# A change to a kernel

A Trainium2 kernel in raw Bass. Each change is traced through the code before it is run; then its result is given, and at the end why.

## The inputs

From the reference program:

~~~python
D_MODEL = 1024
BATCH = 1
SEQ = 512
DEPTH = 2
GROUP_WIDTH = 256
MIX_WIDTH = 4 * GROUP_WIDTH
Q_BLOCK = 128
EPS = 1e-6
D_FF = 2816
A_HEADS = 4
A_HEAD_DIM = 64
IDX_HEADS = 8
IDX_DIM = 32
TOPK_MAX = 256
REL_BUCKETS = 32
REL_MAX_DIST = 128
B_HEADS = 4
B_KEY_DIM = 32
B_VAL_DIM = 64
B_GATE_RANK = 16
B_GATE_TAU = 16.0
B_CHUNK = 64
C_CHANNELS = 256
C_KERNEL = 31
D_HEADS = 4
D_Q_RANK = 256
D_KV_RANK = 128
D_NOPE = 64
D_ROPE = 32
D_V = 64
D_QK = D_NOPE + D_ROPE
ROPE_THETA = 10000.0
IN_WIDTHS = (
    A_HEADS * A_HEAD_DIM, A_HEADS * A_HEAD_DIM, A_HEADS * A_HEAD_DIM,
    IDX_HEADS * IDX_DIM, IDX_DIM, IDX_HEADS,
    B_HEADS * B_KEY_DIM, B_HEADS * B_KEY_DIM, B_HEADS * B_VAL_DIM,
    B_GATE_RANK, B_HEADS * B_VAL_DIM,
    2 * C_CHANNELS,
    D_Q_RANK, D_KV_RANK, D_ROPE,
)
IN_WIDTH = sum(IN_WIDTHS)
N_EVEN = (DEPTH + 1) // 2
N_ODD = DEPTH // 2
HEAD_DIM = 64
ATT_HEADS = D_MODEL // (2 * HEAD_DIM)
ATT_WIDTH = ATT_HEADS * HEAD_DIM
ATT_BLOCK = 128
def setup_inputs(seed=0):
    out = dict(first_inputs(seed))
    for name, value in second_inputs(seed + 1).items():
        if name != "x":
            out[name + "_2"] = value
    return out
def setup_inputs(seed=0):
    import zlib
    import numpy as np
    out = dict(_drawn_inputs(seed))
    spreads = {}
    factors = {'a_q_norm': 6.361,
     'a_k_norm': 6.045,
     'd_qa_norm': 6.422,
     'd_kva_norm': 2.993,
     'd_q_norm': 6.984,
     'd_k_norm': 7.126,
     's5_a_re_2': 200.0,
     'rg_conv_b_2': 4.158,
     'rg_b_r_2': 64.0,
     'rg_b_i_2': 42.476,
     's5_a_im_2': 56.68,
     's5_log_dt_2': 60.368,
     's5_b_re_2': 64.0,
     's5_b_im_2': 64.0,
     's5_c_re_2': 64.0,
     's5_c_im_2': 64.0}
    for name, (base, spread) in spreads.items():
        noise = np.random.default_rng([zlib.crc32(name.encode()), seed]).standard_normal(out[name].shape)
        drawn = base * np.exp(spread * noise) if base else spread * noise
        out[name] = __import__('jax').numpy.asarray(drawn.astype(out[name].dtype))
    for name, factor in factors.items():
        out[name] = (out[name] * factor).astype(out[name].dtype)
    return out
~~~

## The kernel

This version passes the check below. Parts that the changes do not touch are left out, as marked.

~~~python
import math
from itertools import count
import numpy as np
import concourse.bass as bass
from concourse import mybir
from contextlib import ExitStack
F32 = mybir.dt.float32
F32R = mybir.dt.float32r
I32 = mybir.dt.int32
ALU = mybir.AluOpType
ACT = mybir.ActivationFunctionType
AX = mybir.AxisListType
P = 128
SEQ = 512
TB = SEQ // P
# ... lines 16 to 26 left out
B_HEADS, B_KEY, B_VAL, B_CHUNK, B_RANK = 4, 32, 64, 64, 16
NCH = SEQ // B_CHUNK
TAPS = 31
D_HEADS, D_NOPE, D_ROPE, D_V = 4, 64, 32, 64
D_QK = D_NOPE + D_ROPE
E_HEADS, E_DIM, E_ROPE = 8, 64, 16
# ... lines 33 to 37 left out
LRU_TAPS = 4
BIAS_N = 640
# ... lines 40 to 57 left out
    half = D_ROPE // 2
# ... lines 59 to 123 left out
LAYER_ROWS = [("a_q_norm", 1), ("a_k_norm", 1), ("b_gate_bias", 1), ("b_out_norm", 1), ("c_dw_b", 2), ("c_norm", 2),
# ... lines 125 to 134 left out
RL, NRL = row_starts(LAYER_ROWS)
# ... lines 136 to 145 left out
IDX_UNITS = [(tb, h) for tb in (3, 2, 1) for h in range(IDX_HEADS)]
# ... lines 147 to 152 left out
MEAN_BANKS = (5, 6, 7, 4, 5, 6)
assert len(Z_IDX) == len(Z_LABELS) and sum(Z_IDX) == len(IDX_UNITS)
assert len(Z_TAPS) == len(Z_ROUNDS) == NZU and sum(Z_TAPS) == 2 * TAPS
Z_SEQ = []
# ... lines 157 to 165 left out
Z_POS = {t[2]: n for n, t in enumerate(Z_SEQ) if t[0] == "z"}
NZ = len(Z_SEQ)
NIDX = len(IDX_UNITS)
# ... lines 169 to 191 left out
        self.units, self.splits, self.results, self.ffns, self.slots = before
# ... lines 193 to 203 left out
STAGES, _before = {}, (0, 0, 0, 0, [0] * SLOTS)
# ... lines 205 to 208 left out
    STAGES[_n] = Stage(_before, _loads, _n[0] != "in", _ffn)
# ... lines 210 to 229 left out
Y_HYB, Y_EVEN, Y_ODD = [2, 3, 4, 5, 6, 7, 0, 1], [4, 5, 6, 7, 0, 1, 2, 3], list(range(KD))
# ... lines 231 to 236 left out
    def by(self, layer, k):
        return self.start + layer * self.per + k
# ... lines 239 to 241 left out
def program(nc, I, out):
    ctx = ExitStack()
    with ctx:
# ... lines 245 to 250 left out
        def sem(name, per=0, start=0):
            return Sem(ctx.enter_context(nc.semaphore(name)), per, start)
# ... lines 253 to 263 left out
        cur = sb("cur", [P, NRL])
        cur_dw = sb("cur_dw", [P, TAPS * 2])
        relb = sb("relb", [64, A_HEADS])
        hpad = sb("hpad", [P, 2, TAPS - 1 + SEQ])
        att_diag = sb("att_diag", [P, TB, B_HEADS, P])
        xn_more = sb("xn_more", [P, 2, SEQ])
# ... lines 270 to 276 stand in the diff
        w_lo = over("w_lo", [P, SLOTS, KD, P], "wring")
# ... lines 278 to 280 left out
        z_hi = over("z_hi", [P, KD, SEQ], "arena", Z_HI * SEQ * 4)
# ... lines 282 to 285 left out
        pb = [ctx.enter_context(nc.psum_tensor(f"bank{i}", [P, SEQ], F32)) for i in range(8)]
        bias_dram = nc.dram_tensor("bias_by_distance", [A_HEADS, BIAS_N], F32, kind="Internal")
        def C(name):
            a, w = CONST_COLS[name]
            if a >= CONST_W - PRO_W:
                a -= CONST_W - PRO_W
                return arena[:, 12:14, :].rearrange("p t c -> p (t c)")[:, a:a + w]
            return cst[:, a:a + w]
        def T(n):
            return arena[:, n, :]
        def W(n):
            return scratch[:, n, :]
        ident = C("ident")
# ... lines 299 to 301 left out
        gate = [W(9), W(10)]
        sg = arena[:, 44:46, :]
        t_iq, t_ik, t_aq, t_ak, t_av = [0, 1], 2, [3, 4], [5, 6], 7
        t_bq, t_bk, t_bv, t_br, t_ca, t_cg = 9, 10, 11, [13, 14], [15, 16], [17, 18]
        t_dcq, t_dckv, t_kpe, t_dv, t_dq, t_dk = [19, 20], 21, 22, 23, [25, 26, 27, 28], [29, 30, 31, 32]
# ... lines 307 to 323 stand in the diff
            return T(((11, 12, 21) if units is HYB_UNITS else (34, 35, 36))[u % 3])
        def pt_buf(units, u):
# ... lines 326 to 331 stand in the diff
        m8 = small[:, 32:40]
        nmax, psum_, rsum = small[:, 40:44], small[:, 44:48], small[:, 48:52]
        glast = small[:, 52:60]
# ... lines 335 to 393 left out
        unit_ps = sem("unit_ps")
# ... lines 395 to 403 left out
        z_ps = sem("z_ps", 1)
        idx_ps = sem("idx_ps", NIDX)
        z_sb = sem("z_sb", NZ)
        zsq = sem("zsq", 7)
        idx_acc = sem("idx_acc", NIDX)
# ... lines 409 to 413 left out
        smallw_in = sem("smallw_in", 16 * 2)
        gup_in = sem("gup_in", 16)
        hp_ready = sem("hp_ready", 2)
        conv = sem("conv", TAPS * 2)
        conv_sq = sem("conv_sq", 2)
# ... lines 419 to 425 stand in the diff
        g_b = sem("g_b", 7)
        g_exp = sem("g_exp", 5)
        b_qk = sem("b_qk", 3)
        b_kd = sem("b_kd", 1 + B_HEADS)
        kt_ps = sem("kt_ps", 1)
        kt_sb = sem("kt_sb", 1)
        u_ps = sem("u_ps", NCH - 1)
        u_msk = sem("u_msk", NCH - 1)
        s_ready = sem("s_ready", NCH - 1)
        at_ps = sem("at_ps", TB)
        at_sb = sem("at_sb", 2 * TB)
        o_ps = sem("o_ps", 2)
        o_sq = sem("o_sq", 2)
        on_ps = sem("on_ps", 2)
        on_ln = sem("on_ln", 2)
        on_r = sem("on_r", 2)
        o_n = sem("o_n", 2)
        y_b = sem("y_b", 2)
# ... lines 444 to 458 stand in the diff
        att_exp = sem("att_exp", 32)
# ... lines 460 to 523 left out
        D_UNITS = [("D", h, tb) for h in range(D_HEADS) for tb in range(TB)]
        A_UNITS = [("A", h, tb) for h in range(A_HEADS) for tb in range(TB)]
        HYB_UNITS = D_UNITS + A_UNITS
        BM = [u for u, (m, h, tb) in enumerate(HYB_UNITS) if m == "A" and tb > 0]
        block = ctx.enter_context(nc.Block())
        def sp_unit(sp, st, n, used=None):
# ... lines 530 to 534 left out
        def sp_ffn(sp, st, gate, up, down):
# ... lines 536 to 547 left out
            with sp.e.Fori(0, NF // SLOTS) as i:
                for n in range(SLOTS):
                    sp.e.wait_ge(unit_ps.h, u0 + SLOTS * i + (n + 1))
                    sp.e.dma_start(wunit[:, st.slot(n), :].unsqueeze(1), d[:, bass.ds(SLOTS * i + n, 1), :]).then_inc(u_in[st.slot(n)].h, 16)
# ... lines 552 to 558 stand in the diff
                label = Z_LABELS[n] if n < len(Z_LABELS) else "tok"
                if label == "tok":
                    k = 2 * (n - len(Z_LABELS))
                    for q, name in enumerate(("bv", "av")):
                        sp.e.dma_start(u.rearrange("p (k c) -> p k c", k=2)[:, :, q * 256:(q + 1) * 256],
                                       win[:, k:k + 2, WCOL[name]:WCOL[name] + 256]).then_inc(loaded, 16)
                elif label == "ik":
                    for r in range(P // IDX_DIM):
                        sp.e.dma_start(tiles[:, :, r * IDX_DIM:(r + 1) * IDX_DIM],
                                       win[:, :, WCOL["ik"]:WCOL["ik"] + IDX_DIM]).then_inc(loaded, 16)
                elif label == "misc":
                    for c, name, w in MISC:
                        sp.e.dma_start(tiles[:, :, c:c + w], win[:, :, WCOL[name]:WCOL[name] + w]).then_inc(loaded, 16)
                else:
# ... lines 573 to 578 stand in the diff
                u, loaded = sp_unit(sp, st, n, used)
                sp.e.dma_start(u, d[:, k, :]).then_inc(loaded, 16)
        def sp_even(sp):
            e = sp.e
            win = I["ev_w_in_2"][0].rearrange("(k p) n -> p k n", p=P)
# ... lines 584 to 657 left out
        def _(e):
# ... lines 659 to 673 left out
            for i, n in enumerate(("s5_a_re_2", "s5_a_im_2")):
                for q in range(2):
                    e.dma_start(rows[i * SSM_G:(i + 1) * SSM_G, 3, q * SSM_P:(q + 1) * SSM_P], I[n][0]).then_inc(rows_in.h, 16)
            e.dma_start(ldt[64:96, :], I["s5_log_dt_2"][0].unsqueeze(1)).then_inc(ldt_in.h, 16)
            for l in range(DEPTH):
# ... lines 679 to 689 stand in the diff
            sp.l = DEPTH
            sp_even(sp)
            sp_out(sp, STAGES["out", "even"], USE_ODD, I["ev_w_out_2"][0], Y_EVEN)
            sp_ffn(sp, STAGES["ffn", "even"], I["ffn_w_gate_2"][0], I["ffn_w_up_2"][0], I["ffn_w_down_2"][0])
            st = STAGES["in", "odd"]
            win = I["od_w_in_2"][0].rearrange("(k p) n -> p k n", p=P)
# ... lines 696 to 733 left out
        def pe_ffn(pe, st, n, order=tuple(range(KD))):
# ... lines 735 to 861 left out
        def pe_z_mean(pe, i):
            bank = pb[MEAN_BANKS[i]][:, :]
# ... lines 864 to 867 left out
            if i < 4:
                pe.e.wait_ge(zsq.h, zsq.by(pe.l, i + 1))
                nc.tensor.matmul(bank, C("blk64"), T(t_zsq[i]), start=True, stop=True).then_inc(mn_ps.h, 1)
            elif i == 4:
                pe.e.wait_ge(zsq.h, zsq.by(pe.l, 6))
                nc.tensor.matmul(bank, C("mean256"), T(t_zsq[4]), start=True, stop=False)
                nc.tensor.matmul(bank, C("mean256"), T(t_zsq[5]), start=False, stop=True).then_inc(mn_ps.h, 1)
# ... lines 875 to 970 stand in the diff
                if i < U:
# ... lines 972 to 1023 left out
        def hyb_v(m, h, b):
            t = t_dv if m == "D" else t_av
# ... lines 1026 to 1039 stand in the diff
            if u in BM:
                eng.e.wait_ge(att_bm.h, att_bm.by(eng.l, BM.index(u) + 1))
# ... lines 1042 to 1266 left out
        LN_EXP = "natural_log_exp_and_others"
# ... lines 1268 to 1272 left out
        def act_norm(act, n, st=None):
# ... lines 1274 to 1283 left out
        def act_late_norm(act, n, st, g, order=tuple(range(KD))):
# ... lines 1285 to 1311 left out
        def act_ffn(act, st, then=None):
# ... lines 1313 to 1335 left out
        def rstd(act, src, dst, ln, r, k):
            nc.scalar.activation(dst, src, ACT.Ln, bias=C("eps")[0:dst.shape[0], :]).then_inc(ln.h, 1)
            act.e.wait_ge(ln.h, ln.by(act.l, k))
            nc.scalar.activation(dst, dst, ACT.Exp, scale=-0.5).then_inc(r.h, 1)
# ... lines 1340 to 1351 left out
        def act_z(act, st):
# ... lines 1353 to 1356 left out
            for n, t in enumerate(Z_SEQ):
# ... lines 1358 to 1370 left out
                elif t[0] == "z":
# ... lines 1372 to 1381 left out
                    else:
                        f = {"br": ACT.Silu, "cg": ACT.Sigmoid}.get(label[:2], ACT.Copy)
                        scale = float(B_KEY ** -0.5) if label == "bq" else 1.0
# ... lines 1385 to 1390 left out
                    for i in Z_RSTD.get(label, ()):
                        act.e.wait_ge(mn_ps.h, mn_ps.by(act.l, i + 1))
                        if i == 5:
                            act.e.wait_ge(mn_x.h, mn_x.by(act.l, 1))
# ... lines 1395 to 1400 stand in the diff
                              for v in (t_bv, t_av)]
                    for tb in range(TB):
# ... lines 1403 to 1455 stand in the diff
                    if i >= 3:
                        act.e.wait_ge(att_t.h, att_t.by(act.l, i - 2))
                    c = i % 4
                    nc.scalar.activation(p_buf(units, i)[:, 0:N], pb[(0, 1, 4)[i % 3]][:, 0:N], ACT.Exp,
                                         bias=nmax[:, c:c + 1], accum_out=psum_[:, c:c + 1]).then_inc(att_exp.h, 1)
                u = i - 4
                if 0 <= u < U:
# ... lines 1463 to 1469 left out
                    nc.scalar.activation(o_buf(units, p)[:, a:a + 64], pb[6 + u % 2][:, a:a + 64], ACT.Identity,
                                         scale=rsum[:, u % 4:u % 4 + 1]).then_inc(att_on.h, 1)
# ... lines 1472 to 1637 left out
        def _(e):
# ... lines 1639 to 1668 left out
            for i, (dst, n) in enumerate(((col1, NR1), (col2, NR2), (col3, NR3), (s5col, 3 * SSM_G))):
                dst = dst[:, 0:3, :].rearrange("p a c -> p (a c)") if dst is s5col else dst[:, :]
                nc.scalar.activation(dst, pb[ROW_BANKS[i]][:, 0:n], ACT.Copy).then_inc(pro_sb.h, 1)
            for l in range(DEPTH):
# ... lines 1673 to 1676 left out
                act_ffn(act, STAGES["ffn1", l], STAGES["in", l])
# ... lines 1678 to 1684 stand in the diff
            def gain2(i):
# ... lines 1686 to 1706 left out
        def dve_norm(dve, n, g, st=None):
# ... lines 1708 to 1728 left out
        def dve_ffn(dve, st, n, then=None):
# ... lines 1730 to 1757 left out
        def dve_results(dve, st, take, then, g, order=tuple(range(KD))):
# ... lines 1759 to 1800 left out
        TOP_N = TOPK // 8
        def dve_top(dve, first, end):
            for nt in range(first, min(end, 3 * TOP_N)):
                tb, r = 3 - nt // TOP_N, nt % TOP_N
                if r:
                    dve.e.wait_ge(top_rep.h, top_rep.by(dve.l, nt))
                else:
                    dve.e.wait_ge(idx_mask.h, idx_mask.by(dve.l, 4 - tb))
                nc.vector.max(m8, score(tb)).then_inc(top_max.h, 1)
                dve.e.wait_ge(top_max.h, top_max.by(dve.l, nt + 1))
                nc.vector.match_replace(score(tb), m8, score(tb), SENTINEL).then_inc(top_rep.h, 1)
                if r == TOP_N - 1:
                    dve.e.wait_ge(top_rep.h, top_rep.by(dve.l, nt + 1))
                    nc.vector.tensor_scalar(score(tb), score(tb), 0.9 * SENTINEL, NEG, ALU.is_gt, ALU.mult).then_inc(top_done.h, 1)
# ... lines 1815 to 1850 left out
        def dve_z_norm(dve, which):
            for i in which:
# ... lines 1853 to 1855 left out
                col = RL[gc] + (1 if i == 5 else 0)
# ... lines 1857 to 1859 left out
        def dve_z(dve, st):
            ni = nc_ = nt = 0
            for n in range(2, NZU):
# ... lines 1863 to 1870 left out
                dve_z_norm(dve, Z_NORMED.get(n, ()))
# ... lines 1872 to 1929 stand in the diff
                    N = (units[i][2] + 1) * P
                    c = i % 4
                    dve.e.wait_ge(att_s.h, att_s.by(dve.l, i + 1))
                    nc.vector.tensor_reduce(nmax[:, c:c + 1], pb[(0, 1, 4)[i % 3]][:, 0:N], AX.X, ALU.max,
                                            negate=True).then_inc(att_max.h, 1)
                if 1 <= i < U + 1:
                    u = i - 1
                    c = u % 4
                    dve.e.wait_ge(att_exp.h, att_exp.by(dve.l, u + 1))
                    if u >= 4:
                        dve.e.wait_ge(att_on.h, att_on.by(dve.l, u - 3))
                    nc.vector.reciprocal(rsum[:, c:c + 1], psum_[:, c:c + 1]).then_inc(att_rs.h, 1)
                if i >= 2:
                    u = i - 2
                    N = (units[u][2] + 1) * P
                    dve.e.wait_ge(att_t.h, att_t.by(dve.l, u + 1))
# ... lines 1946 to 1951 stand in the diff
                    dve_units(dve, st, i - 15, i - 14)
                if i in (15, 23, 31):
                    n = 4 + (i - 15) // 8
                    y_copied(dve, n - 3)
                    split_chunk(dve, st, n, order[n])
            y_copied(dve, 4)
            split_chunk(dve, st, KD - 1, order[KD - 1])
            dve_units(dve, st, SLOTS, KD)
            dve_units(dve, then, 0, 2)
        def y_copied(dve, n):
            dve.e.wait_ge(y_att.h, y_att.by(dve.l, n))
        def dve_post(dve, m, st, gp, then=None, g=None):
# ... lines 1964 to 2272 left out
        def _(e):
# ... lines 2274 to 2284 left out
            for l in range(DEPTH):
# ... lines 2286 to 2294 left out
                ffn1, ffn2, z, o = [STAGES[n, l] for n in ("ffn1", "ffn2", "in", "out")]
# ... lines 2296 to 2300 left out
                dve_take(dve, ffn1, add_half)
# ... lines 2302 to 2308 stand in the diff
                    name = R1["ffn1_norm"] + (l + 1) * KD
                    dve_results(dve, ffn2, add_half, STAGES["ffn1", l + 1], lambda k: col1[:, name + k:name + k + 1])
                else:
                    dve_ffn(dve, ffn2, l * 3 + 2)
# ... lines 2313 to 2347 left out
        def pool_z(pool):
            for ct in range(2):
                pool.e.wait_ge(z_sb.h, z_sb.by(pool.l, max(Z_POS[f"ca{ct}"], Z_POS[f"cg{ct}"]) + 1))
                nc.gpsimd.tensor_tensor(hpad[:, ct, TAPS - 1:], T(t_ca[ct]), T(t_cg[ct]), ALU.mult).then_inc(hp_ready.h, 1)
        def pool_mixers(pool):
# ... lines 2353 to 2367 stand in the diff
                nc.gpsimd.tensor_tensor(y[:, 2 + pr, :], T(t_o[pr]), T(t_br[pr]), ALU.mult).then_inc(y_b.h, 1)
        def pool_attention(pool):
            for n, u in enumerate(BM):
                _, h, tb = HYB_UNITS[u]
# ... lines 2372 to 2450 left out
    I = {n[3:]: nc.dram_tensor(n, a.shape, mybir.dt.from_np(a.dtype), kind="ExternalInput").ap()
         for n, a in arrays.items()}
# ... lines 2453 to 2456 left out
~~~

## The check

Each version is built for the chip and then run in the instruction-level simulator with its race detector on. The run must end, and the outputs must be finite and agree with the reference within bounds. A version can fail by a data race, a semaphore race, a deadlock, NaN or inf, wrong values, a read of memory that it has not written, or a refusal by the build. The simulator fills memory that was never written with NaN and refuses most reads of bytes that still belong to an earlier tile.

## Change 1, to the kernel above

~~~diff
--- before.py
+++ after.py
@@ -270,7 +270,7 @@
         b_mn, b_la = xn_more[:, 0, :], xn_more[:, 1, :]
         small = sb("small", [P, 64])
         arena = sb("arena", [P, 46, SEQ])
-        w_uq = arena[:, 43:45, 0:384]
+        w_uq = arena[:, 29:31, 0:384]
         w_ukv = arena[:, 45, :]
         Z_HI = 36
         wunit = wring[:, :, :, :].rearrange("p s k c -> p (s k c)").rearrange("p (u c) -> p u c", u=SLOTS)
@@ -307,17 +307,18 @@
         t_gl, t_iw = 24, 45
         t_zsq = [25, 26, 27, 28, 29, 30, 31]
         t_zr = [32, 7, 8, 11, 12, 32]
-        t_hc, t_csq, t_cr = [15, 16], [17, 18], 19
+        t_hc, t_csq, t_cr = [15, 16], [17, 18], 37
         t_hraw, t_hsq, t_hr, t_hn = [0, 1], [2, 36], [37, 39], [40, 41]
-        t_ab, t_qe, t_kdt, t_um = 23, 38, 42, 9
-        t_o, t_osq, t_or = [10, 20], [17, 18], [2, 36]
+        t_ab, t_qe, t_kdt, t_um = 23, 44, 42, 9
+        t_o, t_osq, t_or = [10, 20], [39, 41], [2, 36]
         t_bm = [0, 1, 40]
         t_score = 33
         sc_at = {3: 0, 2: 512, 1: 896}
         scores = arena[:, 33:36, :].rearrange("p t c -> p (t c)")
-        w_e1, w_e1n, w_e2 = 4, 5, 6
+        w_e1, w_e1n, w_e2 = 8, 9, 10
         idx_r = [W(8), W(9), W(10), T(44)]
-        kdm = [W(7), W(8), W(9), W(10)]
+        kdm = [W(4), W(5), W(6), W(7)]
+        k_gain, k_rot = b_mn[64:96, :], b_la[64:96, :]
         def Sst(c):
             return scratch[:, (c - 1) // 2, ((c - 1) % 2) * 256:((c - 1) % 2) * 256 + 256]
         def p_buf(units, u):
@@ -326,6 +327,7 @@
             return T(((19, 22) if units is HYB_UNITS else (37, 39))[u % 2])
         def o_buf(units, p):
             return T(((17, 18) if units is HYB_UNITS else (18, 19))[p % 2])
+        b_values = arena[:, t_bv:t_bv + 2, :].rearrange("p t c -> p (t c)").rearrange("p (b c) -> p b c", b=TB)
         def score(tb):
             return scores[:, sc_at[tb]:sc_at[tb] + (tb + 1) * P]
         wA = small[:, 0:32]
@@ -419,7 +421,7 @@
         mn_ps = sem("mn_ps", 7)
         mn_ln = sem("mn_ln", 7)
         mn_r = sem("mn_r", 7)
-        mn_x = sem("mn_x", 9)
+        mn_x = sem("mn_x", 11)
         y_conv = sem("y_conv", 2)
         gate_log_ps = sem("gate_log_ps", 1)
         g_abs = sem("g_abs", 4)
@@ -444,15 +446,15 @@
         dv_ps = sem("dv_ps", 2)
         dv_sb = sem("dv_sb", 2)
         dh_ps = sem("dh_ps", 8)
-        dh_sq = sem("dh_sq", 8)
+        dh_sq = sem("dh_sq", 16)
         dn_ps = sem("dn_ps", 8)
         dn_ln = sem("dn_ln", 8)
         dn_r = sem("dn_r", 8)
         dn_x = sem("dn_x", 8)
-        dr_ps = sem("dr_ps", 8)
-        dr_s = sem("dr_s", 8)
-        dr_c = sem("dr_c", 8)
-        dh_ready = sem("dh_ready", 8)
+        dr_ps = sem("dr_ps", 5)
+        dr_s = sem("dr_s", 5)
+        dr_c = sem("dr_c", 4)
+        dh_ready = sem("dh_ready", 4)
         att_bm = sem("att_bm", 12)
         att_s = sem("att_s", 32)
         att_max = sem("att_max", 32)
@@ -552,7 +554,7 @@
             for k in range(NF // SLOTS * SLOTS, NF):
                 u, loaded = sp_unit(sp, st, 2 * NF + k)
                 sp.e.dma_start(u, d[:, k, :]).then_inc(loaded, 16)
-        def sp_z(sp, st, win):
+        def sp_z(sp, st, win, l):
             for n in range(NZU):
                 u, loaded = sp_unit(sp, st, n)
                 tiles = u.rearrange("p (k c) -> p k c", k=KD)
@@ -573,6 +575,10 @@
                     name, c = (label[:-1], int(label[-1])) if label[-1] in "01" else (label, 0)
                     a = WCOL[name] + c * P
                     sp.e.dma_start(tiles, win[:, :, a:a + P]).then_inc(loaded, 16)
+            sp.e.wait_ge(mn_ps.h, mn_ps.by(l, 5))
+            sp.e.wait_ge(z_ps.h, z_ps.by(l, 1))
+            sp.e.dma_start(w_uq, I["d_uq"][l].rearrange("(k p) n -> p k n", p=P)).then_inc(smallw_in.h, 16)
+            sp.e.dma_start(w_ukv, I["d_ukv"][l]).then_inc(smallw_in.h, 16)
         def sp_out(sp, st, used, w, order):
             d = w.rearrange("(j p) n -> p j n", p=P)
             for n, k in enumerate(order):
@@ -679,11 +685,7 @@
                 sp.l = l
                 sp_ffn(sp, STAGES["ffn1", l], I["ffn1_gate"][l], I["ffn1_up"][l], I["ffn1_down"][l])
                 e.dma_start(gup[:, :], I["b_gate_up"][l]).then_inc(gup_in.h, 16)
-                sp_z(sp, STAGES["in", l], I["w_in"][l].rearrange("(k p) n -> p k n", p=P))
-                sp.e.wait_ge(unit_ps.h, STAGES["out", l].units)
-                sp.e.wait_ge(idx_acc.h, idx_acc.by(sp.l, NIDX))
-                e.dma_start(w_uq, I["d_uq"][l].rearrange("(k p) n -> p k n", p=P)).then_inc(smallw_in.h, 16)
-                e.dma_start(w_ukv, I["d_ukv"][l]).then_inc(smallw_in.h, 16)
+                sp_z(sp, STAGES["in", l], I["w_in"][l].rearrange("(k p) n -> p k n", p=P), l)
                 sp_out(sp, STAGES["out", l], None, I["w_out"][l], Y_HYB)
                 sp_ffn(sp, STAGES["ffn2", l], I["ffn2_gate"][l], I["ffn2_up"][l],
                        I["ffn2_down"][l])
@@ -875,96 +877,102 @@
             else:
                 pe.e.wait_ge(zsq.h, zsq.by(pe.l, 7))
                 nc.tensor.matmul(bank, C("mean128"), T(t_zsq[6]), start=True, stop=True).then_inc(mn_ps.h, 1)
-        def pe_mixers(pe):
-            pe.e.wait_ge(z_sb.h, z_sb.by(pe.l, NZ))
-            pe.e.wait_ge(smallw_in.h, smallw_in.by(pe.l, 16 * 2))
+        def pe_values(pe):
             pe.e.wait_ge(mn_x.h, mn_x.by(pe.l, 7))
             for q in range(2):
                 for r in range(2):
                     tb = 2 * q + r
-                    mm = nc.tensor.matmul(pb[6 + q][:, r * 256:(r + 1) * 256], T(t_dckv)[:, tb * P:(tb + 1) * P],
+                    mm = nc.tensor.matmul(pb[4 + q][:, r * 256:(r + 1) * 256], T(t_dckv)[:, tb * P:(tb + 1) * P],
                                           w_ukv.rearrange("p (h t) -> p h t", h=D_HEADS)[:, :, D_NOPE:],
                                           start=True, stop=True)
                 mm.then_inc(dv_ps.h, 1)
-            for i in range(8 + 2):
+        def pe_chunk(pe, c):
+            r = 64 * (c % 2)
+            if c == 0:
+                pe.e.wait_ge(kt_sb.h, kt_sb.by(pe.l, 1))
+            if c >= 2:
+                pe.e.wait_ge(u_msk.h, u_msk.by(pe.l, c - 1))
+            nc.tensor.matmul(pb[6 + c % 2][:, 0:256], T(t_kdt)[r:r + 64, (c // 2) * P:(c // 2 + 1) * P],
+                             b_values[r:r + 64, c // 2, :], start=True, stop=True).then_inc(u_ps.h, 1)
+        def pe_inside(pe, tb):
+            if tb == 0:
+                pe.e.wait_ge(dv_sb.h, dv_sb.by(pe.l, 2))
+                pe.e.wait_ge(b_kd.h, b_kd.by(pe.l, 1 + B_HEADS))
+            if tb >= 2:
+                pe.e.wait_ge(at_sb.h, at_sb.by(pe.l, 2 * (tb - 1)))
+            for h in range(B_HEADS):
+                mm = nc.tensor.matmul(pb[4 + tb % 2][:, h * P:(h + 1) * P], kdm[h][:, tb * P:(tb + 1) * P],
+                                      W(w_e1)[:, tb * P:(tb + 1) * P], start=True, stop=True)
+            mm.then_inc(at_ps.h, 1)
+        def pe_mixers(pe):
+            pe.e.wait_ge(z_sb.h, z_sb.by(pe.l, NZ - 1))
+            pe.e.wait_ge(smallw_in.h, smallw_in.by(pe.l, 16 * 2))
+            pe.e.wait_ge(mn_x.h, mn_x.by(pe.l, 6))
+            for i in range(8 + 1):
                 if i < 8:
                     raw = pb[i % 2]
-                    if i == 1:
-                        pe.e.wait_ge(mn_ln.h, mn_ln.by(pe.l, 6))
                     if i >= 2:
-                        pe.e.wait_ge(dh_sq.h, dh_sq.by(pe.l, i - 1))
+                        pe.e.wait_ge(dh_sq.h, dh_sq.by(pe.l, 2 * (i - 1)))
                     h = i % 4
                     if i < 4:
                         for k in range(2):
                             mm = nc.tensor.matmul(raw[0:D_QK, :], w_uq[:, k, h * D_QK:(h + 1) * D_QK], T(t_dcq[k]),
                                                   start=(k == 0), stop=(k == 1))
                     else:
-                        nc.tensor.matmul(raw[0:D_NOPE, :], w_ukv[:, h * P:h * P + D_NOPE], T(t_dckv), start=True, stop=True)
-                        mm = nc.tensor.matmul(raw[64:96, :], ident[64:96, 64:96], T(t_kpe)[64:96, :], start=True, stop=True)
+                        mm = nc.tensor.matmul(raw[0:D_NOPE, :], w_ukv[:, h * P:h * P + D_NOPE], T(t_dckv), start=True, stop=True)
                     mm.then_inc(dh_ps.h, 1)
-                if 1 <= i < 9:
+                if i >= 1:
                     u = i - 1
-                    pe.e.wait_ge(dh_sq.h, dh_sq.by(pe.l, u + 1))
+                    pe.e.wait_ge(dh_sq.h, dh_sq.by(pe.l, 2 * u + 1))
                     if u >= 1:
                         pe.e.wait_ge(dn_ln.h, dn_ln.by(pe.l, u))
                     nc.tensor.matmul(pb[2][0:D_QK, :], C("mean96")[0:D_QK, :], T(t_hsq[u % 2])[0:D_QK, :],
                                      start=True, stop=True).then_inc(dn_ps.h, 1)
-                if i >= 2:
+                if i == 1:
+                    pe.e.wait_ge(mn_x.h, mn_x.by(pe.l, 8))
+                    nc.tensor.matmul(pb[3][64:96, :], C("rot96")[64:96, 64:96], k_gain, start=True, stop=True).then_inc(dr_ps.h, 1)
+                    pe.e.wait_ge(z_sb.h, z_sb.by(pe.l, NZ))
+                    pe.e.wait_ge(b_qk.h, b_qk.by(pe.l, 3))
+                    for tb in range(TB):
+                        mm = nc.tensor.transpose(pb[7][:, tb * P:(tb + 1) * P], W(w_e2)[:, tb * P:(tb + 1) * P], ident)
+                    mm.then_inc(kt_ps.h, 1)
+                if 2 <= i < 6:
                     u = i - 2
                     pe.e.wait_ge(dn_x.h, dn_x.by(pe.l, u + 1))
-                    if u >= 1:
-                        pe.e.wait_ge(dr_s.h, dr_s.by(pe.l, u))
+                    pe.e.wait_ge(dr_s.h, dr_s.by(pe.l, u + 1))
                     nc.tensor.matmul(pb[3][0:D_QK, :], C("rot96")[0:D_QK, :], T(t_hn[u % 2])[0:D_QK, :],
                                      start=True, stop=True).then_inc(dr_ps.h, 1)
-            pe.e.wait_ge(b_qk.h, b_qk.by(pe.l, 3))
-            pe.e.wait_ge(dv_sb.h, dv_sb.by(pe.l, 2))
-            for tb in range(TB):
-                mm = nc.tensor.transpose(pb[7][:, tb * P:(tb + 1) * P], W(w_e2)[:, tb * P:(tb + 1) * P], ident)
-            mm.then_inc(kt_ps.h, 1)
-            pe.e.wait_ge(kt_sb.h, kt_sb.by(pe.l, 1))
-            pe.e.wait_ge(dn_ln.h, dn_ln.by(pe.l, 8))
-            pe.e.wait_ge(dr_s.h, dr_s.by(pe.l, 8))
-            bv = arena[:, t_bv:t_bv + 2, :].rearrange("p t c -> p (t c)").rearrange("p (b c) -> p b c", b=TB)
-            for c in range(NCH - 1):
-                r = 64 * (c % 2)
-                if c >= 2:
-                    pe.e.wait_ge(u_msk.h, u_msk.by(pe.l, c - 1))
-                nc.tensor.matmul(pb[2 + c % 2][:, 0:256], T(t_kdt)[r:r + 64, (c // 2) * P:(c // 2 + 1) * P],
-                                 bv[r:r + 64, c // 2, :], start=True, stop=True).then_inc(u_ps.h, 1)
-            pe.e.wait_ge(conv_sq.h, conv_sq.by(pe.l, 2))
-            pe.e.wait_ge(dv_sb.h, dv_sb.by(pe.l, 1))
-            nc.tensor.matmul(pb[6][:, :], C("mean256"), T(t_csq[0]), start=True, stop=False)
-            nc.tensor.matmul(pb[6][:, :], C("mean256"), T(t_csq[1]), start=False, stop=True).then_inc(mn_ps.h, 1)
-            pe.e.wait_ge(b_kd.h, b_kd.by(pe.l, 1 + B_HEADS))
-            for tb in range(TB):
-                bank = pb[4 + tb % 2]
-                if tb >= 2:
-                    pe.e.wait_ge(at_sb.h, at_sb.by(pe.l, 2 * (tb - 1)))
-                for h in range(B_HEADS):
-                    mm = nc.tensor.matmul(bank[:, h * P:(h + 1) * P], kdm[h][:, tb * P:(tb + 1) * P],
-                                          W(w_e1)[:, tb * P:(tb + 1) * P], start=True, stop=True)
-                mm.then_inc(at_ps.h, 1)
-            pe.e.wait_ge(at_sb.h, at_sb.by(pe.l, 2 * TB))
-            pe.e.wait_ge(s_ready.h, s_ready.by(pe.l, NCH - 1))
-            pe.e.wait_ge(dh_sq.h, dh_sq.by(pe.l, 8))
+                if i == 2:
+                    pe_values(pe)
+                if i >= 2:
+                    pe_chunk(pe, i - 2)
+                if i >= 5:
+                    pe_inside(pe, i - 5)
+                if i == 6:
+                    pe.e.wait_ge(dr_s.h, dr_s.by(pe.l, 5))
+                    pe.e.wait_ge(conv_sq.h, conv_sq.by(pe.l, 2))
+                    nc.tensor.matmul(pb[3][:, :], C("mean256"), T(t_csq[0]), start=True, stop=False)
+                    nc.tensor.matmul(pb[3][:, :], C("mean256"), T(t_csq[1]), start=False, stop=True).then_inc(mn_ps.h, 1)
+            pe.e.wait_ge(dh_sq.h, dh_sq.by(pe.l, 16))
             for pr in range(2):
-                o = pb[pr]
-                for c in range(NCH):
-                    cols = slice(c * B_CHUNK, (c + 1) * B_CHUNK)
-                    half = slice(c % 2 * B_CHUNK, (c % 2 + 1) * B_CHUNK)
+                for tb in range(TB):
+                    pe.e.wait_ge(at_sb.h, at_sb.by(pe.l, 2 * (tb + 1)))
                     for q in range(2):
                         h = 2 * pr + q
-                        mm = nc.tensor.matmul(o[64 * q:64 * q + 64, cols], bv[:, c // 2, h * B_VAL:(h + 1) * B_VAL],
-                                              att_diag[:, c // 2, h, half], start=True, stop=(c == 0),
-                                              skip_group_check=True)
-                    if c:
-                        mm = nc.tensor.matmul(o[:, cols], Sst(c)[:, pr * P:(pr + 1) * P], T(t_qe)[:, cols],
-                                              start=False, stop=True, skip_group_check=True)
+                        nc.tensor.matmul(pb[pr][64 * q:64 * q + 64, tb * P:(tb + 1) * P], b_values[:, tb, h * B_VAL:(h + 1) * B_VAL],
+                                         att_diag[:, tb, h, :], start=True, stop=False, skip_group_check=True)
+            for pr in range(2):
+                for c in range(1, NCH):
+                    cols = slice(c * B_CHUNK, (c + 1) * B_CHUNK)
+                    pe.e.wait_ge(s_ready.h, s_ready.by(pe.l, c))
+                    mm = nc.tensor.matmul(pb[pr][:, cols], Sst(c)[:, pr * P:(pr + 1) * P], T(t_qe)[:, cols],
+                                          start=False, stop=True, skip_group_check=True)
                 mm.then_inc(o_ps.h, 1)
-            for pr in range(2):
-                pe.e.wait_ge(o_sq.h, o_sq.by(pe.l, pr + 1))
-                pe.e.wait_ge(u_msk.h, u_msk.by(pe.l, NCH - 1))
-                nc.tensor.matmul(pb[2 + pr][:, :], C("blk64"), T(t_osq[pr]), start=True, stop=True).then_inc(on_ps.h, 1)
+            pe_out_mean(pe, 0)
+        def pe_out_mean(pe, pr):
+            pe.e.wait_ge(o_sq.h, o_sq.by(pe.l, pr + 1))
+            pe.e.wait_ge(u_msk.h, u_msk.by(pe.l, NCH - 1))
+            nc.tensor.matmul(pb[6 + pr][:, :], C("blk64"), T(t_osq[pr]), start=True, stop=True).then_inc(on_ps.h, 1)
         def pe_attention(pe, units, ops):
             U = len(units)
             for i in range(U + 6):
@@ -1026,14 +1034,17 @@
             v = arena[:, t:t + 2, :].rearrange("p t c -> p (t c)").rearrange("p (b c) -> p b c", b=TB)
             return v[:, b, h * 64:(h + 1) * 64]
         def hyb_ready(eng, u):
-            if u == 0:
+            if u == 1:
+                pe_out_mean(eng, 1)
+            if u == 2:
+                eng.e.wait_ge(dn_ln.h, dn_ln.by(eng.l, 8))
+                eng.e.wait_ge(mn_ln.h, mn_ln.by(eng.l, 7))
+            if u == 3:
                 eng.e.wait_ge(on_ln.h, on_ln.by(eng.l, 2))
-                eng.e.wait_ge(y_conv.h, y_conv.by(eng.l, 2))
-                eng.e.wait_ge(kt_sb.h, kt_sb.by(eng.l, 1))
-                eng.e.wait_ge(at_sb.h, at_sb.by(eng.l, 2 * TB))
             m, h, tb = HYB_UNITS[u]
             if m == "D" and tb == 0:
-                eng.e.wait_ge(dh_ready.h, dh_ready.by(eng.l, 5 + h))
+                eng.e.wait_ge(dh_ready.h, dh_ready.by(eng.l, h + 1))
+                eng.e.wait_ge(dn_x.h, dn_x.by(eng.l, 5 + h))
             if m == "A" and h == 0 and tb == 0:
                 eng.e.wait_ge(mn_x.h, mn_x.by(eng.l, 4))
                 eng.e.wait_ge(pro_sb.h, 4 + 2 + A_HEADS)
@@ -1395,6 +1406,7 @@
                         rstd(act, pb[MEAN_BANKS[i]][:, :], T(t_zr[i]), mn_ln, mn_r, i + 1)
                 else:
                     act_units(act, st, NZU - 1, NZU)
+                    act_decays(act)
                     act.e.wait_ge(unit_ps.h, st.units + NZU)
                     act.e.wait_ge(mn_x.h, mn_x.by(act.l, 6))
                     bv, av = [arena[:, v:v + 2, :].rearrange("p t c -> p (t c)").rearrange("p (b c) -> p b c", b=TB)
@@ -1403,53 +1415,67 @@
                         nc.scalar.activation(bv[:, tb, :], pb[4 + tb][:, 0:256], ACT.Copy)
                         ins = nc.scalar.activation(av[:, tb, :], pb[4 + tb][:, 256:512], ACT.Copy)
                     ins.then_inc(z_sb.h, 1)
-        def act_mixers(act):
+        def act_decays(act):
             g = 1.0 / 16
+            act.e.wait_ge(idx_acc.h, idx_acc.by(act.l, NIDX))
             act.e.wait_ge(g_b.h, g_b.by(act.l, 7))
-            b16 = b_mn
-            nc.scalar.activation(T(t_qe), b16, ACT.Exp, scale=g).then_inc(g_exp.h, 1)
+            nc.scalar.activation(T(t_qe), b_mn, ACT.Exp, scale=g).then_inc(g_exp.h, 1)
             nc.scalar.activation(W(w_e1), b_la, ACT.Exp, scale=g).then_inc(g_exp.h, 1)
             nc.scalar.activation(W(w_e1n), b_la, ACT.Exp, scale=-g).then_inc(g_exp.h, 1)
             nc.scalar.activation(W(w_e2), T(t_ab), ACT.Exp, scale=g).then_inc(g_exp.h, 1)
-            nc.scalar.activation(glast[:, 0:NCH], b16.rearrange("p (c t) -> p c t", c=NCH)[:, :, B_CHUNK - 1],
+            nc.scalar.activation(glast[:, 0:NCH], b_mn.rearrange("p (c t) -> p c t", c=NCH)[:, :, B_CHUNK - 1],
                                  ACT.Exp, scale=g).then_inc(g_exp.h, 1)
-            for q in range(2):
-                act.e.wait_ge(dv_ps.h, dv_ps.by(act.l, q + 1))
-                act.e.wait_ge(g_exp.h, g_exp.by(act.l, 4))
-                nc.scalar.activation(T(t_dv + q), pb[6 + q][:, :], ACT.Copy).then_inc(dv_sb.h, 1)
+        def act_mixers(act):
             for i in range(8 + 1):
                 if i < 8:
                     act.e.wait_ge(dh_ps.h, dh_ps.by(act.l, i + 1))
                     if i >= 2:
                         act.e.wait_ge(dn_x.h, dn_x.by(act.l, i - 1))
-                    nc.scalar.activation(T(t_hraw[i % 2])[0:D_QK, :], pb[i % 2][0:D_QK, :], ACT.Copy)
-                    nc.scalar.activation(T(t_hsq[i % 2])[0:D_QK, :], pb[i % 2][0:D_QK, :], ACT.Square).then_inc(dh_sq.h, 1)
+                    w = D_QK if i < 4 else D_NOPE
+                    if i in (4, 5):
+                        nc.scalar.activation(T(t_hsq[i % 2])[64:96, :], T(t_kpe)[64:96, :], ACT.Square)
+                    nc.scalar.activation(T(t_hsq[i % 2])[0:w, :], pb[i % 2][0:w, :], ACT.Square).then_inc(dh_sq.h, 1)
+                    nc.scalar.activation(T(t_hraw[i % 2])[0:w, :], pb[i % 2][0:w, :], ACT.Copy).then_inc(dh_sq.h, 1)
                 if i >= 1:
                     u = i - 1
                     act.e.wait_ge(dn_ps.h, dn_ps.by(act.l, u + 1))
-                    if u >= 2:
+                    if 2 <= u < 6:
                         act.e.wait_ge(dh_ready.h, dh_ready.by(act.l, u - 1))
+                    elif u >= 6:
+                        act.e.wait_ge(dn_x.h, dn_x.by(act.l, u - 1))
                     rstd(act, pb[2][0:D_QK, :], T(t_hr[u % 2])[0:D_QK, :], dn_ln, dn_r, u + 1)
-            act.e.wait_ge(kt_ps.h, kt_ps.by(act.l, 1))
-            nc.scalar.activation(T(t_kdt), pb[7][:, :], ACT.Copy).then_inc(kt_sb.h, 1)
+                if i == 1:
+                    act.e.wait_ge(kt_ps.h, kt_ps.by(act.l, 1))
+                    nc.scalar.activation(T(t_kdt), pb[7][:, :], ACT.Copy).then_inc(kt_sb.h, 1)
+                if i == 2:
+                    for q in range(2):
+                        act.e.wait_ge(dv_ps.h, dv_ps.by(act.l, q + 1))
+                        act.e.wait_ge(g_exp.h, g_exp.by(act.l, 4))
+                        nc.scalar.activation(T(t_dv + q), pb[4 + q][:, :], ACT.Copy).then_inc(dv_sb.h, 1)
+                if i == 4:
+                    for ct in range(2):
+                        act.e.wait_ge(conv.h, conv.by(act.l, TAPS * (ct + 1)))
+                        nc.scalar.activation(T(t_csq[ct]), T(t_hc[ct]), ACT.Square).then_inc(conv_sq.h, 1)
+                if i == 7:
+                    act.e.wait_ge(mn_ps.h, mn_ps.by(act.l, 7))
+                    rstd(act, pb[3][:, :], T(t_cr), mn_ln, mn_r, 7)
+            act.e.wait_ge(mn_x.h, mn_x.by(act.l, 11))
             for ct in range(2):
-                act.e.wait_ge(conv.h, conv.by(act.l, TAPS * (ct + 1)))
-                nc.scalar.activation(T(t_csq[ct]), T(t_hc[ct]), ACT.Square).then_inc(conv_sq.h, 1)
-            act.e.wait_ge(mn_ps.h, mn_ps.by(act.l, 7))
-            rstd(act, pb[6][:, :], T(t_cr), mn_ln, mn_r, 7)
+                nc.scalar.activation(y[:, 4 + ct, :], T(t_hc[ct]), ACT.Silu).then_inc(y_conv.h, 1)
+            nc.scalar.preload_act_table_set(LN_EXP)
             for pr in range(2):
                 act.e.wait_ge(o_ps.h, o_ps.by(act.l, pr + 1))
-                nc.scalar.activation(T(t_o[pr]), pb[pr][:, :], ACT.Copy)
-                nc.scalar.activation(T(t_osq[pr]), pb[pr][:, :], ACT.Square).then_inc(o_sq.h, 1)
-            for pr in range(2):
-                act.e.wait_ge(on_ps.h, on_ps.by(act.l, pr + 1))
-                rstd(act, pb[2 + pr][:, :], T(t_or[pr]), on_ln, on_r, pr + 1)
-            act.e.wait_ge(mn_x.h, mn_x.by(act.l, 9))
-            for ct in range(2):
-                nc.scalar.activation(y[:, 4 + ct, :], T(t_hc[ct]), ACT.Silu).then_inc(y_conv.h, 1)
-        def act_attention(act, units, ytile, st, order, mixed, then):
+                nc.scalar.activation(T(t_osq[pr]), pb[pr][:, :], ACT.Square)
+                nc.scalar.activation(T(t_o[pr]), pb[pr][:, :], ACT.Copy).then_inc(o_sq.h, 1)
+        def hyb_out_factor(act, i):
+            if i in (1, 2):
+                act.e.wait_ge(on_ps.h, on_ps.by(act.l, i))
+                rstd(act, pb[6 + i - 1][:, :], T(t_or[i - 1]), on_ln, on_r, i)
+        def act_attention(act, units, ytile, st, order, mixed, then, first=None):
             U = len(units)
             for i in range(U + 6):
+                if first:
+                    first(act, i)
                 if i < U:
                     N = (units[i][2] + 1) * P
                     act.e.wait_ge(att_max.h, att_max.by(act.l, i + 1))
@@ -1678,7 +1704,8 @@
                 act_norm(act, l * 3 + 1, STAGES["in", l])
                 act_z(act, STAGES["in", l])
                 act_mixers(act)
-                act_attention(act, HYB_UNITS, lambda p: (6, 7, 0, 1)[p], STAGES["out", l], Y_HYB, hyb_mixed, STAGES["ffn2", l])
+                act_attention(act, HYB_UNITS, lambda p: (6, 7, 0, 1)[p], STAGES["out", l], Y_HYB, hyb_mixed, STAGES["ffn2", l],
+                              hyb_out_factor)
                 act_late_norm(act, l * 3 + 2, STAGES["ffn2", l], gain("ffn2_norm"), AFTER_OUT)
                 act_ffn(act, STAGES["ffn2", l], STAGES["ffn1", l + 1] if l + 1 < DEPTH else None)
             act.l = DEPTH
@@ -1872,58 +1899,86 @@
                 dve_top(dve, nt, nt + Z_ROUNDS[n])
                 nt += Z_ROUNDS[n]
         HEAD_TOP = sum(Z_ROUNDS)
-        HEAD_PART = 1
-        CHUNK_PART = -(-(3 * TOP_N - HEAD_TOP - 9 * HEAD_PART) // (NCH - 1))
+        HEAD_PART = 2
+        def dve_chunk(dve, c):
+            dve.e.wait_ge(u_ps.h, u_ps.by(dve.l, c + 1))
+            um = Sst(1) if c == 0 else T(t_um)[:, (c % 2) * 256:(c % 2) * 256 + 256]
+            nc.vector.tensor_tensor(um, pb[6 + c % 2][:, 0:256], C("headblk"), ALU.mult).then_inc(u_msk.h, 1)
+            dve.e.wait_ge(u_msk.h, u_msk.by(dve.l, c + 1))
+            if c == 0:
+                dve.e.sem_inc(s_ready.h, 1)
+            else:
+                dve.e.wait_ge(s_ready.h, s_ready.by(dve.l, c))
+                nc.vector.scalar_tensor_tensor(out=Sst(c + 1), in0=Sst(c), scalar=glast[:, c:c + 1], in1=um,
+                                               op0=ALU.mult, op1=ALU.add).then_inc(s_ready.h, 1)
+        def dve_inside(dve, tb):
+            dve.e.wait_ge(at_ps.h, at_ps.by(dve.l, tb + 1))
+            for q in range(2):
+                r = slice(64 * q, 64 * q + 64)
+                src = pb[4 + tb % 2][r, :].rearrange("p (h c) -> p h c", h=B_HEADS)[:, :, r]
+                tri = C("tri")[r, :].unsqueeze(1).to_broadcast([64, B_HEADS, B_CHUNK])
+                nc.vector.tensor_tensor(att_diag[r, tb, :, r], src, tri, ALU.mult).then_inc(at_sb.h, 1)
         def dve_mixers(dve):
             for n, (e_, t) in enumerate(((T(t_qe), t_bq), (W(w_e1), t_bq), (W(w_e2), t_bk))):
                 dve.e.wait_ge(g_exp.h, g_exp.by(dve.l, (1, 2, 4)[n]))
                 nc.vector.tensor_tensor(e_, e_, T(t), ALU.mult).then_inc(b_qk.h, 1)
+            dve.e.wait_ge(g_exp.h, g_exp.by(dve.l, 5))
+            dve.e.wait_ge(z_sb.h, z_sb.by(dve.l, Z_POS["misc"] + 1))
+            kcol = cur[64:96, RL["d_k_norm"]:RL["d_k_norm"] + 1]
+            nc.vector.tensor_scalar(k_gain, T(t_kpe)[64:96, :], kcol, None, ALU.mult)
+            nc.vector.scalar_tensor_tensor(out=k_rot, in0=T(t_kpe)[64:96, :], scalar=kcol, in1=C("cos96")[64:96, :],
+                                           op0=ALU.mult, op1=ALU.mult).then_inc(mn_x.h, 1)
             for i in range(8 + 1):
+                if i == 1:
+                    dve.e.wait_ge(dr_ps.h, dr_ps.by(dve.l, 1))
+                    nc.vector.tensor_tensor(k_gain, pb[3][64:96, :], C("sin96")[64:96, :], ALU.mult).then_inc(dr_s.h, 1)
+                    dve.e.wait_ge(dr_s.h, dr_s.by(dve.l, 1))
+                    dve.e.wait_ge(mn_x.h, mn_x.by(dve.l, 8))
+                    nc.vector.tensor_tensor(k_rot, k_rot, k_gain, ALU.add).then_inc(mn_x.h, 1)
+                if 1 <= i < 5:
+                    u = i - 1
+                    dve.e.wait_ge(dr_ps.h, dr_ps.by(dve.l, u + 2))
+                    nc.vector.tensor_tensor(T(t_hr[u % 2])[0:D_QK, :], pb[3][0:D_QK, :], C("sin96")[0:D_QK, :],
+                                            ALU.mult).then_inc(dr_s.h, 1)
                 if i < 8:
-                    col = RL["d_q_norm" if i < 4 else "d_k_norm"]
                     dve.e.wait_ge(dn_r.h, dn_r.by(dve.l, i + 1))
+                    dve.e.wait_ge(dh_sq.h, dh_sq.by(dve.l, 2 * i + 2))
+                if i < 4:
+                    col = RL["d_q_norm"]
                     if i >= 2:
                         dve.e.wait_ge(dr_c.h, dr_c.by(dve.l, i - 1))
                     nc.vector.scalar_tensor_tensor(out=T(t_hn[i % 2])[0:D_QK, :], in0=T(t_hraw[i % 2])[0:D_QK, :],
                                                    scalar=cur[0:D_QK, col:col + 1], in1=T(t_hr[i % 2])[0:D_QK, :],
                                                    op0=ALU.mult, op1=ALU.mult).then_inc(dn_x.h, 1)
-                if i >= 1:
-                    u = i - 1
-                    dve.e.wait_ge(dr_ps.h, dr_ps.by(dve.l, u + 1))
-                    nc.vector.tensor_tensor(T(t_hr[u % 2])[0:D_QK, :], pb[3][0:D_QK, :], C("sin96")[0:D_QK, :],
-                                            ALU.mult).then_inc(dr_s.h, 1)
-                dve_top(dve, HEAD_TOP + i * HEAD_PART, HEAD_TOP + (i + 1) * HEAD_PART)
-            for c in range(NCH - 1):
-                dve.e.wait_ge(u_ps.h, u_ps.by(dve.l, c + 1))
-                um = Sst(1) if c == 0 else T(t_um)[:, (c % 2) * 256:(c % 2) * 256 + 256]
-                nc.vector.tensor_tensor(um, pb[2 + c % 2][:, 0:256], C("headblk"), ALU.mult).then_inc(u_msk.h, 1)
-                dve.e.wait_ge(u_msk.h, u_msk.by(dve.l, c + 1))
-                if c == 0:
-                    dve.e.sem_inc(s_ready.h, 1)
-                else:
-                    dve.e.wait_ge(s_ready.h, s_ready.by(dve.l, c))
-                    nc.vector.scalar_tensor_tensor(out=Sst(c + 1), in0=Sst(c), scalar=glast[:, c:c + 1], in1=um,
-                                                   op0=ALU.mult, op1=ALU.add).then_inc(s_ready.h, 1)
-                top = HEAD_TOP + 9 * HEAD_PART + c * CHUNK_PART
-                dve_top(dve, top, top + CHUNK_PART)
-            dve.e.wait_ge(mn_r.h, mn_r.by(dve.l, 7))
-            for ct in range(2):
-                col = RL["c_norm"] + ct
-                nc.vector.scalar_tensor_tensor(out=T(t_hc[ct]), in0=T(t_hc[ct]), scalar=cur[:, col:col + 1], in1=T(t_cr),
-                                               op0=ALU.mult, op1=ALU.mult).then_inc(mn_x.h, 1)
-            for tb in range(TB):
-                dve.e.wait_ge(at_ps.h, at_ps.by(dve.l, tb + 1))
-                for q in range(2):
-                    r = slice(64 * q, 64 * q + 64)
-                    src = pb[4 + tb % 2][r, :].rearrange("p (h c) -> p h c", h=B_HEADS)[:, :, r]
-                    tri = C("tri")[r, :].unsqueeze(1).to_broadcast([64, B_HEADS, B_CHUNK])
-                    nc.vector.tensor_tensor(att_diag[r, tb, :, r], src, tri, ALU.mult).then_inc(at_sb.h, 1)
-            for pr in range(2):
+                elif i < 8:
+                    col = RL["d_k_norm"]
+                    if i == 4:
+                        dve.e.wait_ge(mn_x.h, mn_x.by(dve.l, 9))
+                    nc.vector.scalar_tensor_tensor(out=T(t_dk[i - 4])[0:D_NOPE, :], in0=T(t_hraw[i % 2])[0:D_NOPE, :],
+                                                   scalar=cur[0:D_NOPE, col:col + 1], in1=T(t_hr[i % 2])[0:D_NOPE, :],
+                                                   op0=ALU.mult, op1=ALU.mult)
+                    nc.vector.tensor_tensor(T(t_dk[i - 4])[64:96, :], k_rot, T(t_hr[i % 2])[64:96, :], ALU.mult).then_inc(dn_x.h, 1)
+                if 1 <= i < NCH:
+                    dve_chunk(dve, i - 1)
+                if i >= 4 and i < 8:
+                    dve_inside(dve, i - 4)
+                if i == 7:
+                    dve.e.wait_ge(mn_r.h, mn_r.by(dve.l, 7))
+                    for ct in range(2):
+                        col = RL["c_norm"] + ct
+                        nc.vector.scalar_tensor_tensor(out=T(t_hc[ct]), in0=T(t_hc[ct]), scalar=cur[:, col:col + 1], in1=T(t_cr),
+                                                       op0=ALU.mult, op1=ALU.mult).then_inc(mn_x.h, 1)
+                top = HEAD_TOP + i * HEAD_PART
+                dve_top(dve, top, top + HEAD_PART)
+            dve_top(dve, top + HEAD_PART, 3 * TOP_N)
+        def hyb_out_norm(dve, i):
+            if i in (2, 3):
+                pr = i - 2
                 col = RL["b_out_norm"]
                 dve.e.wait_ge(on_r.h, on_r.by(dve.l, pr + 1))
                 nc.vector.scalar_tensor_tensor(out=T(t_o[pr]), in0=T(t_o[pr]), scalar=cur[:, col:col + 1],
                                                in1=T(t_or[pr]), op0=ALU.mult, op1=ALU.mult).then_inc(o_n.h, 1)
-        def dve_attention(dve, units, st, order, then):
+        def dve_attention(dve, units, st, order, then, first=None):
             U = len(units)
             for i in range(U + 2):
                 if i < U:
@@ -1946,6 +2001,8 @@
                     if u >= 2:
                         dve.e.wait_ge(att_o.h, att_o.by(dve.l, u - 1))
                     nc.vector.tensor_copy(pt_buf(units, u)[:, 0:N], pb[2 + u % 2][:, 0:N]).then_inc(att_pt.h, 1)
+                if first:
+                    first(dve, i)
                 if 8 <= i < 12:
                     split_chunk(dve, st, i - 8, order[i - 8])
                 if 15 <= i < 15 + SLOTS:
@@ -2302,7 +2359,7 @@
                 dve_norm(dve, l * 3 + 1, gain("mix_norm"), z)
                 dve_z(dve, z)
                 dve_mixers(dve)
-                dve_attention(dve, HYB_UNITS, o, Y_HYB, ffn2)
+                dve_attention(dve, HYB_UNITS, o, Y_HYB, ffn2, hyb_out_norm)
                 dve_results(dve, o, add, ffn2, gain("ffn2_norm"), AFTER_OUT)
                 if l + 1 < DEPTH:
                     dve_ffn(dve, ffn2, l * 3 + 2, STAGES["ffn1", l + 1])
@@ -2353,15 +2410,14 @@
             pool.e.wait_ge(g_exp.h, g_exp.by(pool.l, 3))
             nc.gpsimd.tensor_tensor(W(w_e1n), W(w_e1n), T(t_bk), ALU.mult).then_inc(b_kd.h, 1)
             pool.e.wait_ge(b_kd.h, b_kd.by(pool.l, 1))
-            pool.e.wait_ge(g_exp.h, g_exp.by(pool.l, 5))
-            for h in range(B_HEADS):
-                nc.gpsimd.tensor_scalar(kdm[h], W(w_e1n), C("headcol")[:, h:h + 1], None, ALU.mult).then_inc(b_kd.h, 1)
-            for u in range(8):
-                dst = T((t_dq + t_dk)[u])[0:D_QK, :]
+            pool.e.wait_ge(z_sb.h, z_sb.by(pool.l, NZ))
+            for u in range(4):
+                nc.gpsimd.tensor_scalar(kdm[u], W(w_e1n), C("headcol")[:, u:u + 1], None, ALU.mult).then_inc(b_kd.h, 1)
+                dst = T(t_dq[u])[0:D_QK, :]
                 pool.e.wait_ge(dn_x.h, dn_x.by(pool.l, u + 1))
                 nc.gpsimd.tensor_tensor(dst, T(t_hn[u % 2])[0:D_QK, :], C("cos96")[0:D_QK, :], ALU.mult).then_inc(dr_c.h, 1)
                 pool.e.wait_ge(dr_c.h, dr_c.by(pool.l, u + 1))
-                pool.e.wait_ge(dr_s.h, dr_s.by(pool.l, u + 1))
+                pool.e.wait_ge(dr_s.h, dr_s.by(pool.l, u + 2))
                 nc.gpsimd.tensor_tensor(dst, dst, T(t_hr[u % 2])[0:D_QK, :], ALU.add).then_inc(dh_ready.h, 1)
             for pr in range(2):
                 pool.e.wait_ge(o_n.h, o_n.by(pool.l, pr + 1))
~~~

### Trace

1. Hunks in order.
 - `w_uq` moves from arena tiles 43:45 to 29:31. `w_ukv` stays in tile 45.
 - `t_cr` goes 19→37, `t_qe` 38→44, `t_osq` [17,18]→[39,41]. `w_e1, w_e1n, w_e2` become scratch 8, 9, 10 and `kdm` scratch 4..7. `k_gain` and `k_rot` are partitions 64:96 of `b_mn` and `b_la`. `b_values` is named once.
 - Semaphore counts: `mn_x` 11, `dh_sq` 16, `dr_ps` 5, `dr_s` 5, `dr_c` 4, `dh_ready` 4.
 - `sp_z` takes `l` and loads the small weights after `mn_ps` 5 and `z_ps` 1.
 - `pe_mixers` interleaves values (banks 4, 5), chunks (6, 7), inside blocks (4, 5), heads (0, 1), head means (2), rotations and the conv mean (3). `pe_out_mean` uses banks 6, 7.
 - `hyb_ready` spreads its waits over u = 1, 2, 3.
 - ACT gains `act_decays`, a reordered `act_mixers` and `hyb_out_factor`.
 - DVE gains `dve_chunk`, `dve_inside`, a new loop and `hyb_out_norm`. Pool handles four q heads only.

2. Is `w_uq` loaded over live squares? Tiles 29 and 30 are `t_zsq[4]` and `t_zsq[5]`. Both are read by the fifth mean (`i == 4`), whose second matmul carries `mn_ps`. `mn_ps.by(l, 5)` therefore closes it. The later overwrite is `T(t_dk[0])`, at DVE i=4 after `dn_r` 5. That follows `dn_ps` 5 at PE i=5, behind the last `w_uq` matmul at PE i=3, and matmuls complete in program order. For tile 45 (`t_iw`) the increment of `z_ps` is left out.

3. Do `k_gain` and `k_rot` overwrite decays still being read? DVE waits `g_exp` 5, and the fifth activation is the last to read `b_mn`. The `b_la` readers are increments 2 and 3 on the same engine. That is ordered. `t_qe` = 44 is also `idx_r[3]`, and `act_decays` first waits `idx_acc` for all `NIDX`.

4. The `mn_x` count: the z norms supply 7 (PE used `by(7)` before). The `k_rot` product gives 8, the add 9 and the two conv norms 10 and 11. PE waits 8 before the k rotation, DVE 9 at i=4, ACT 11 before Silu. The numbers agree.

5. Does the new interleaving deadlock?
 - DVE i=1 needs `dr_ps` 1 and 2. PE gives 1 at i=1 and 2 at i=2, after `dn_x` 1 from DVE i=0 and `dr_s` 1, which DVE issues before waiting for `dr_ps` 2.
 - DVE i=4 needs `dr_ps` 5 (PE i=5), `dn_r` 5 and `at_ps` 1 (PE i=5). `pe_inside(0)` needs `b_kd` 5, so Pool's `kdm[3]`, which follows `dh_ready` 3. That needs `dr_s` 4 from DVE i=3.
 - DVE i=7 needs `dn_r` 8, `u_ps` 7, `at_ps` 4 and `mn_r` 7. PE i=8 gives the matmuls after `u_msk` 5 and `at_sb` 4, both from DVE i=5. ACT gives `mn_r` 7 at i=7.
 - No cycle appears in the printed lines.

6. Banks. Bank 7 holds the transposes until `kt_sb` 1, awaited by `pe_chunk` 0. Banks 4 and 5 pass from values to inside blocks behind `dv_sb` 2. Bank 3 passes to the conv mean behind `dr_s` 5. The token copies read banks 4..7, and PE waits `z_sb` NZ before first touching bank 7. `pe_out_mean(0)` waits `o_sq` 1 before attention takes bank 0, and u=1 waits `o_sq` 2 through `pe_out_mean(1)` before bank 1.

7. Tile 37 has two names: `t_cr` is now 37, while the unchanged line has `t_hr` = [37, 39]. Are the uses separated? ACT at i=7:
 - `dn_x` by i-1 = 6 is awaited, then raw head 7 is copied.
 - u=6: `dn_ps` 7 is awaited, then `elif u >= 6` awaits `dn_x` 5. `rstd(... T(t_hr[0]) ...)` writes tile 37 and raises `dn_r` 7.
 - `if i == 7`: `mn_ps` 7 is awaited, then `rstd(act, pb[3][:, :], T(t_cr), ...)`. Its Ln writes all of tile 37 at once.
 
 DVE at i=6 waits `dn_r` 7, then reads `T(t_hr[0])[0:D_NOPE]` into `t_dk[2]` and `T(t_hr[0])[64:96]` in the next product. Only the latter increments `dn_x` to 7.

8. Does `mn_ps` 7 imply `dn_x` 7? PE issues the conv mean at its i=6, after `dr_s` 5 (DVE i=4) and `conv_sq` 2 (ACT i=4). Its other waits by then reach `dh_sq` 11, `u_msk` 3 (DVE i=3), `dn_ln` 5 and earlier ones. `dn_ps` 7 comes later, at PE i=7. So `mn_ps` 7 precedes even the start of head 6's factor and cannot follow its DVE reader. No ACT wait between `dn_r` 7 and the Ln into tile 37 names `dn_x` 7. The write and the two DVE reads are unordered. The Trainium skill's architecture page says engines run in parallel and synchronize only through semaphores.

9. Remaining reuse. `t_osq[0]` = 39 is `t_hr[1]`, last read at DVE i=7 before the `mn_x` 11 that ACT awaits. `t_osq[1]` = 41 is `t_hn[1]`, last read by Pool before `dh_ready` 4, awaited by ACT at u=5. Both are ordered.

10. Weighing: the one fault found is the conv factor written by ACT into tile 37 while DVE may still read head 6's factor there. The ordering is missing on every schedule, and the accesses fall close together because both follow `dn_r` 7. The race detector should report it before any comparison of outputs, although wrong k values for head 2 could result too. The forecast is a data race in SBUF.

Verdict before the run: it fails with a data race (chance of passing: 5 in 100).

### Result

The version failed with a data race.

~~~text
RaceCondition: Single-core race (core 0)
WRITE(arena) without proper synchronization with prior op WRITE(arena) which is Activation instruction #333, but this WRITE is only synchronized with Activation instructions through #332.
Prior Instruction I-9915 : ACT Activation wait:S[dn_ln]>=7 out=[dt.float32@arena_set+18944:[[23552, 96], [1, 512]]] in=[dt.float32@arena_set+18944:[[23552, 96], [1, 512]], 0, -0.5, 0] func=ActivationFunctionType.Exp  update:S[dn_r]++1
Current Instruction I-9917 : ACT Activation wait:S[mn_ps]>=7 out=[dt.float32@arena_set+18944:[[23552, 128], [1, 512]]] in=[dt.float32@bank3_set:[[512, 128], [1, 512]], dt.float32@cst_set+3525:[[3689, 128], [1, 1]], 1, 0] func=ActivationFunctionType.Ln  update:S[mn_ln]++1
~~~

## Trying a fix

Step 8 names this fault. I-9915 is the Exp half of `rstd`, raising `dn_r` to 7 from `t_hr[0]`; I-9917 is the conv `Ln` after `mn_ps` 7. Both write tile 37 (18944 = 37 * 512). Tile 38, which `t_qe` vacated, suits `t_cr` without another wait.

~~~diff
--- before.py
+++ after.py
@@ -308,5 +308,5 @@
         t_zsq = [25, 26, 27, 28, 29, 30, 31]
         t_zr = [32, 7, 8, 11, 12, 32]
-        t_hc, t_csq, t_cr = [15, 16], [17, 18], 37
+        t_hc, t_csq, t_cr = [15, 16], [17, 18], 38
         t_hraw, t_hsq, t_hr, t_hn = [0, 1], [2, 36], [37, 39], [40, 41]
         t_ab, t_qe, t_kdt, t_um = 23, 44, 42, 9
@@ -962,10 +962,9 @@
                         nc.tensor.matmul(pb[pr][64 * q:64 * q + 64, tb * P:(tb + 1) * P], b_values[:, tb, h * B_VAL:(h + 1) * B_VAL],
                                          att_diag[:, tb, h, :], start=True, stop=False, skip_group_check=True)
-            for pr in range(2):
-                for c in range(1, NCH):
-                    cols = slice(c * B_CHUNK, (c + 1) * B_CHUNK)
-                    pe.e.wait_ge(s_ready.h, s_ready.by(pe.l, c))
-                    mm = nc.tensor.matmul(pb[pr][:, cols], Sst(c)[:, pr * P:(pr + 1) * P], T(t_qe)[:, cols],
-                                          start=False, stop=True, skip_group_check=True)
+                    for c in range(max(1, 2 * tb), 2 * tb + 2):
+                        cols = slice(c * B_CHUNK, (c + 1) * B_CHUNK)
+                        pe.e.wait_ge(s_ready.h, s_ready.by(pe.l, c))
+                        mm = nc.tensor.matmul(pb[pr][:, cols], Sst(c)[:, pr * P:(pr + 1) * P], T(t_qe)[:, cols],
+                                              start=False, stop=True, skip_group_check=True)
                 mm.then_inc(o_ps.h, 1)
             pe_out_mean(pe, 0)
~~~

Tile 38 has no other printed name outside `z_hi`, whose reads end before the mixers, so the race closes. The second edit mends a hidden fault: by the Trainium skill's PSUM page, each later `start=True` clears the bank's written-bits, so state matmuls would overwrite earlier blocks; each block now gets its states first. All semaphore counts stay. Left-out uses of tile 38, or another hidden race in this large change, remain the risk. Chance of passing: 77 in 100.

The patched version passed the check.

The run confirms that the patched version, not run on a chip, passes; it proves neither hunk alone. Tile 38 cures the race without another wait. Interleaving cures the PSUM fault that the code shows, but gives up the two passes: bank 0's later inside matmuls, and all of bank 1's, now follow state waits. "whose reads end before the mixers" was a guess at left-out lines. The second edit could have kept both passes with `start=(tb == 0)` on the inside matmuls: the later ones would find their bits clear, overwrite and set them, and the state matmuls would then add.

## Why change 1 failed

The deciding rule comes from the message: this write must be synchronized with the completion of the prior write to the same bytes, even though both are on ACT. Before the change `t_cr` was 19, apart from both tiles of `t_hr`, so the conv factor needed no such order.

The second fault follows from the code; no run reported it. By the Trainium skill's PSUM page a start clears the written bits of the whole bank in its quadrants, and a matmul with `start=False` overwrites where the bit is clear. With `start=True` at every `tb` ahead of all state matmuls, the inside terms of chunks 1 to 5 would be lost. Before the change each chunk's state matmul came before the next chunk's start.

A chip would likely be harmed (not run). DVE reads tile 37 after `dn_r` 7, and no semaphore holds back the Ln until those reads are done. Whether the two ACT writes alone would go wrong there is not settled.

The trace in hindsight. Steps 7 and 8 decided it. The partner that the message names is ACT's own Exp, while the trace paired the Ln with DVE's reads of the same factor, so the try's "Step 8 names this fault" holds for the tile and the missing order, not for the pair. Both pairs lack the same ordering; the DVE pair follows from the code but is not named by the run. The trace missed a fault: step 6 followed banks 0 and 1 without their `start` flags, and step 10 weighed the race alone, although the change splits the inside and state matmuls into two passes while keeping `start=True` at every `tb`. Step 2 left the increment of `z_ps` open, and step 4 took the seven earlier `mn_x` increments from the old wait; the failing result settles neither, though the patched version passed with those lines unchanged.

To carry over. When a scratch tile is renumbered, list every other name holding that number and check that the new write is ordered, directly or through a chain of waits, after the old value's last readers and after its writer, even when that writer is on the same engine. When accumulating matmuls are split into passes, check what each `start=True` clears in the whole bank.
